# A change to a kernel

A Trainium2 kernel in raw Bass. Each change is traced through the code before it is run; then its result is given, and at the end why.

## The inputs

From the reference program:

~~~python
D_MODEL = 1024
BATCH = 1
SEQ = 256
DEPTH = 2
DEC_BATCH = 8
DEC_SEQ = 4
PAST_LEN = 2048
PAGE_SIZE = 128
D_MIX = D_MODEL
GROUP_W = D_MIX // 4
H_A = 4
HD_A = GROUP_W // H_A
CONV_W = 4
LRU_C = 8.0
H_B = 4
DK_B = GROUP_W // H_B
DV_B = GROUP_W // H_B
H_C = 4
DK_C = GROUP_W // H_C
DV_C = GROUP_W // H_C
H_D = 4
DK_D = GROUP_W // H_D
DV_D = GROUP_W // H_D
CHUNK = 64
ROPE_BASE = 10000.0
D_FF = 2816
N_EXPERTS = 8
TOP_K = 2
D_FF_EXPERT = 1408
N_DENSE = (DEPTH + 1) // 2
N_MOE = DEPTH // 2
ALPHA = (2.0 * DEPTH) ** 0.25
BETA = (8.0 * DEPTH) ** -0.25
LN_EPS = 1e-5
HEAD_EPS = 1e-6
NEG_BIG = -1e30
LB_FLOOR = 1e-30
PROJ_SIZES = (GROUP_W, GROUP_W,
              H_B * DK_B, H_B * DK_B, H_B * DV_B, H_B * DV_B, H_B, H_B,
              H_C * DK_C, H_C * DK_C, H_C * DV_C, H_C * DV_C,
              H_D * DK_D, H_D * DK_D, H_D * DV_D, H_D * DV_D)
D_IN = sum(PROJ_SIZES)
kernel_name = 'hybrid_rglru_mlstm_retnet_hgrn2_decode_step'
~~~

The reference program's inputs, by name, type and shape:

~~~text
x_prompt: float32 [1, 256, 1024]
x_sample: float32 [8, 4, 1024]
state_rglru_h: float32 [2, 8, 256]
state_rglru_conv: float32 [2, 8, 3, 256]
state_mlstm_C: float32 [2, 8, 4, 64, 64]
state_mlstm_n: float32 [2, 8, 4, 64]
state_mlstm_m: float32 [2, 8, 4]
state_ret_S: float32 [2, 8, 4, 64, 64]
state_hgrn_S: float32 [2, 8, 4, 64, 64]
w_in: float32 [2, 1024, 3592]
w_out: float32 [2, 1024, 1024]
ln_mix_g: float32 [2, 1024]
ln_mix_b: float32 [2, 1024]
ln_ffn_g: float32 [2, 1024]
ln_ffn_b: float32 [2, 1024]
conv_w: float32 [2, 4, 256]
conv_b: float32 [2, 256]
lru_wr: float32 [2, 4, 64, 64]
lru_br: float32 [2, 256]
lru_wi: float32 [2, 4, 64, 64]
lru_bi: float32 [2, 256]
lru_lambda: float32 [2, 256]
mlstm_bi: float32 [2, 4]
mlstm_bf: float32 [2, 4]
mlstm_norm_g: float32 [2, 256]
ret_norm_g: float32 [2, 256]
hgrn_lb: float32 [2, 256]
hgrn_norm_g: float32 [2, 256]
ffn_w1: float32 [1, 1024, 2816]
ffn_w3: float32 [1, 1024, 2816]
ffn_w2: float32 [1, 2816, 1024]
moe_router: float32 [1, 1024, 8]
moe_router_b: float32 [1, 8]
moe_w1: float32 [1, 8, 1024, 1408]
moe_w3: float32 [1, 8, 1024, 1408]
moe_w2: float32 [1, 8, 1408, 1024]
~~~

## The kernel

This version passes the check below. Parts that the changes do not touch are left out, as marked.

~~~python
from contextlib import ExitStack
import numpy as np
import concourse.bass as bass
from concourse import mybir
F32 = mybir.dt.float32
U32 = mybir.dt.uint32
ALU = mybir.AluOpType
ACT = mybir.ActivationFunctionType
AX_X = mybir.AxisListType.X
P = 128
D, KT = 1024, 8
SEQ, NB, DSEQ = 256, 8, 4
NS = NB * DSEQ
T = SEQ + NS
DEPTH, GW, NH, HD = 2, 256, 4, 64
# ... lines 16 to 19 left out
NPT = 28
XA, GA, QB, KB, VB, OB, QC, KC, VC, GC, QD, FD, ID, GD = range(0, NPT, 2)
ALPHA = (2.0 * DEPTH) ** 0.25
LN_EPS, HEAD_EPS = 1e-5, 1e-6
TINY = 2.0 ** -60
WP = 3 + SEQ + NB * (3 + DSEQ)
WC = WP - 3
SC = 3 + SEQ
WS = SEQ + P + NS
LEVELS = (64, 32, 16, 8, 4, 2, 1)
NEG = -1e30
U_IN, U_OUT = (0, 33), (14, 47)
U_UP, U_DOWN, U_MOE = 18, 29, 51
CAP = 96
UP_SLOTS = ((6, 7), (0, 1))
DOWN_SLOTS = ((2, 3, 4), (8, 9, 10))
E_SLOTS = (0, 1, 6, 7, 8, 9, 10, 2, 3, 4, 5)
# ... lines 37 to 44 stand in the diff
for _name, _rows in (("ln_mix_g", 16), ("ln_mix_b", 16), ("ln_ffn_g", 16), ("ln_ffn_b", 16), ("conv_w", 16),
                     ("conv_b", 4), ("lru_br", 4), ("lru_bi", 4), ("lru_lambda", 4), ("mlstm_norm_g", 4),
                     ("ret_norm_g", 4), ("hgrn_norm_g", 4), ("hgrn_lb", 4)):
    VEC[_name] = (sum(r for _, r in VEC.values()), _rows)
NVEC = sum(r for _, r in VEC.values())
SEMAPHORES = """
# ... lines 51 to 64 stand in the diff
    def put(name, a):
        nonlocal at
        a = np.asarray(a, np.float32)
        full = np.zeros((P,) + a.shape[1:], np.float32)
# ... lines 69 to 95 left out
    lg = np.log1p(-(2.0 ** (-5.0 - np.arange(NH))))
# ... lines 97 to 120 left out
def decoder_kernel(nc, A, out, tab, where):
    with ExitStack() as ctx:
        def sb(name, shape):
            return ctx.enter_context(nc.sbuf_tensor(name, shape, F32))
        S = {n: ctx.enter_context(nc.semaphore(n)) for n in SEMAPHORES}
        full = [ctx.enter_context(nc.semaphore(f"slot_full_{i}")) for i in range(17)]
        UP = sb("up_slots", [P, 11, 2048])
        OV = sb("overlay", [P, 11264])
        TB = sb("tables", [P, tab.shape[1]])
        X = sb("x", [P, KT, T])[:, :, :]
# ... lines 131 to 133 left out
        MB = sb("mix_or_moe", [P, 8576])
        WG = sb("gate_weights", [P, KT, 8])
        LW = sb("lru_weights", [P, 2, 2, P])
# ... lines 137 to 139 left out
        SM = sb("small", [P, 640])
        LC = sb("layer_consts", [P, 16])
        RW = sb("router", [P, KT, NE])
        RB = sb("router_bias", [P, NE])
        PS = ctx.enter_context(nc.psum_tensor("ps", [P, 8, 512], F32))
        def tb(name):
            at, rows, shape = where[name]
            n = int(np.prod(shape))
            a = TB[0:rows, at:at + n]
            if len(shape) == 2:
                a = a.rearrange("p (a b) -> p a b", a=shape[0])
            return a
# ... lines 152 to 160 left out
        ident = tb("ident")
        onesc = tb("ones")
        proj = cut(OV, 0, NPT, T)
        mixed = cut(OV, NPT * T, KT, T)
        ROWS = OV[0:NH, (NPT + KT) * T:11264]
# ... lines 166 to 175 left out
        scr = UP[:, 8:11, :].rearrange("p a b -> p (a b)")
        R = [scr[:, 640 * i:640 * i + 640] for i in range(9)]
        VT = cut(MB, 0, 3, 6 * P)
        KTK = cut(MB, 2304, 2, 3, 2 * P)
        S0 = cut(MB, 3840, 3, 2 * NB * HD)
        WT = cut(MB, 6912, NH, WS)
# ... lines 182 to 194 left out
        def slot(s):
            return UP[:, s, :].rearrange("p (k n) -> p k n", k=8)
# ... lines 197 to 206 left out
        QH = sb("sample_queries", [P, 2, 2, NS])
        GE = sb("end_decay", [P, 2, 1 + NB])
        SC0 = sb("chunk_state", [P, 2, HD])
        N0S = sb("tmp_small", [P, 64])
        rli, rlf, rtmp = ROWS[:, 0:T], ROWS[:, T:2 * T], ROWS[:, 2 * T:3 * T]
        risc = ROWS[:, 3 * T:3 * T + NS]
        rb, rm = SM[0:NH, 0:T], SM[0:NH, T:2 * T]
        gsb = SM[0:8, 0:T]
        mcol = SM[:, 2 * T:2 * T + 24].rearrange("p (t k h) -> p t k h", t=3, k=2)
        A2 = {n: R[i][:, 0:2 * WP].rearrange("p (a w) -> p a w", a=2)
              for n, i in (("xc", 1), ("r", 2), ("ig", 3), ("a", 4), ("h", 5), ("om", 6))}
        xpad = R[0][:, 0:2 * WP].rearrange("p (a w) -> p a w", a=2)
        C2 = [R[i][:, 0:2 * T].rearrange("p (a t) -> p a t", a=2) for i in range(9)]
        rotmp = MB[:, 6912:6912 + 4 * T].rearrange("p (a t) -> p a t", a=4)
# ... lines 221 to 226 stand in the diff
        Y = proj[:, QC:QC + 6]
        Y_RET, Y_ML, Y_HG = 0, 2, 4
        SQ6 = proj[:, QB:QB + 6]
        SD6 = proj[:, QD:QD + 6]
        NL = len(LEVELS) + 1
# ... lines 232 to 251 left out
        def _(sp):
# ... lines 253 to 268 left out
            def refill(s, dst, src):
                sp.dma_start(dst, src).then_inc(full[s], 16)
# ... lines 271 to 273 left out
            for l in range(DEPTH):
                if l:
                    sp.wait_ge(S["g_ps"], l)
# ... lines 277 to 347 left out
        def _(pool):
# ... lines 349 to 355 left out
            for l in range(DEPTH):
# ... lines 357 to 382 left out
                def store(dst, src, **kw):
                    pool.dma_start(dst, src, **kw).then_inc(S["states_stored"], 16)
# ... lines 385 to 403 left out
        def _(pe):
            def mm(o, lhsT, rhs, start=True, stop=True):
                return pe.matmul(o, lhsT, rhs, start=start, stop=stop)
            def tr(o, src, k):
                return pe.transpose(o, src, ident[0:k, 0:k])
# ... lines 409 to 412 left out
            tr(PS[:, 1, P:P + 32], nrows[0:32, :], 32).then_inc(S["cols_ps"], 1)
# ... lines 414 to 429 left out
            def tile_out(bank, w, nk, rhs, k0=0, kend=None):
                kend = nk if kend is None else kend
                for k in range(nk):
                    last = mm(PS[:, bank, 0:T], w(k), rhs[:, k0 + k], k0 + k == 0, k0 + k == kend - 1)
# ... lines 434 to 465 stand in the diff
                    for h in range(NH):
                        r, p = rows_of(h)
                        kk, qq = proj[r:r + HD, k + p], proj[r:r + HD, q + p]
# ... lines 469 to 493 left out
                def key(buf, t, h):
                    return KTK[0:(P if t < 2 else NS), buf, t, h * HD:h * HD + HD]
                def sample_states(buf, bank):
                    for h in range(NH):
# ... lines 498 to 506 stand in the diff
                outputs(4, 1, value(1), lambda r, p, b: s0(1)[r:r + HD, p, b, :]).then_inc(S["ry_ps"], 1)
                pe.wait_ge(S["rk_done"], done)
                for h in range(NH):
                    r, p = rows_of(h)
                    o = PS[r:r + HD, 6, p * HD:p * HD + HD]
                    mm(o, key(1, 0, h), value(1)(0, h), True, False)
# ... lines 513 to 544 stand in the diff
                        .to_broadcast([HD, HD])).then_inc(S["my_ps"], 1)
                pe.wait_ge(S["mk_done"], done)
# ... lines 547 to 556 left out
                pe.wait_ge(S["mst_done"], done)
                for e in range(NL):
                    lo = 2 * (e % 2)
# ... lines 560 to 566 stand in the diff
                            last = mm(PS[:, lo + h % 2, (2 * c + p) * P:(2 * c + p) * P + P],
                                      kk[r:r + HD, p, c * P:c * P + P], qq[r:r + HD, p, c * P:c * P + P])
                        if e >= NL - 3:
# ... lines 570 to 572 left out
                pe.wait_ge(S["hk_ready"], done)
# ... lines 574 to 580 left out
                pe.wait_ge(S["hl_done"], NL * done)
# ... lines 582 to 600 left out
                pe.wait_ge(S["sq6_done"], done)
                for i in range(6):
                    last = mm(PS[:, i, 0:T], tb("headmean"), SQ6[:, i])
                last.then_inc(S["var_ps"], 1)
                pe.wait_ge(S["outc_done"], done)
# ... lines 606 to 624 stand in the diff
                    s = 2 + u
                    pe.wait_ge(full[s], 16 * ((LOADS_L1[s] if l else 0) + 1))
                    if u >= 2:
                        pe.wait_ge(S["ev_d"], D_OUT[l] + u - 1)
                    for b in range(2):
                        last = tile_out(2 * (u % 2) + b, lambda k: slot(s)[:, k, b * P:b * P + P], KT, mixed)
                    last.then_inc(S["ps"], 1)
# ... lines 632 to 635 left out
                if l == 0:
                    def up(n, h):
                        for j, s in enumerate(UP_SLOTS[h]):
                            pe.wait_ge(full[s], n * 8 + (16 * ((0, 7)[h] + 1) - 8 * h))
                            for b in range(2):
                                last = tile_out(4 * h + 2 * j + b, lambda k: slot(s)[:, k, b * P:b * P + P], KT, X)
                        last.then_inc(S["ps"], 1)
                    pe.wait_ge(S["ev_d"], D_UP)
                    with pe.Fori(0, 5) as i:
                        for h in range(2):
                            pe.wait_ge(S["ev_d"], i * 2 + (D_UP + h - 1))
                            up(i * 2 + h, h)
                    pe.wait_ge(S["ev_d"], D_UP + 9)
                    up(10, 0)
                    pe.wait_ge(S["ev_d"], D_UP + 11)
                    for m in range(4):
                        if m >= 2:
                            pe.wait_ge(S["ev_d"], D_DOWN + m - 1)
                        for j, s in enumerate(DOWN_SLOTS[m % 2]):
                            before = (1, 0)[m % 2] + m // 2
                            pe.wait_ge(full[s], 16 * (before + 1))
# ... lines 657 to 660 left out
                        last.then_inc(S["ps"], 1)
# ... lines 662 to 667 left out
            last.then_inc(S["logits_ps"], 1)
# ... lines 669 to 672 left out
            last.then_inc(S["xtk_ps"], 1)
# ... lines 674 to 730 left out
            with pe.If(dense):
                pe.wait_ge(S["gbc_done"], 1)
                with pe.Fori(0, NE) as e:
# ... lines 734 to 742 left out
                    for j in range(6):
                        pe.wait_ge(full[11 + j], e * 16 + 16)
                    for m in range(KT):
                        if m >= 2:
                            pe.wait_ge(S["moe_y"], e * KT + (m - 1))
                        tile_out(4 + m % 2, lambda k: W2[:, k, m * P:m * P + P], FT_E, hid_e).then_inc(S["dn_ps"], 1)
                    pe.wait_ge(S["dn_ps"], e * KT + KT)
                    pe.sem_inc(S["w2_used"], 1)
            with pe.Else():
                pe.wait_ge(S["gbc_done"], 1)
                for e in range(NE):
                    mm(PS[:, e, 0:T], ident[0:NE, e:e + 1].to_broadcast([NE, P]), PROW).then_inc(S["pb_ps"], 1)
                pe.wait_ge(S["sg_done"], 1)
# ... lines 756 to 766 left out
            last.then_inc(S["y_ps"], 1)
        @block.scalar
        def _(act):
            def f(o, i, fn, **kw):
                return act.activation(o, i, fn, **kw)
# ... lines 772 to 774 left out
            f(X[:, 4:8, SEQ:T], PS[:, 7, :].rearrange("p (k t) -> p k t", k=4)[:, :, 0:NS], ACT.Copy
              ).then_inc(S["ev_a"], 2)
            act.wait_ge(S["prep_e"], 1)
            f(N0S[:, 0:4], N0S[:, 0:4], ACT.Exp).then_inc(S["prep_exp"], 1)
            act.wait_ge(S["prep_s"], 1)
            f(N0S[:, 40:44], N0S[:, 40:44], ACT.Exp).then_inc(S["prep_exp"], 1)
            def layer_norm(q, l, g, b):
                for h in range(2):
                    act.wait_ge(S["ln_xc"], 2 * q + h + 1)
                    f(SQ[:, 4 * h:4 * h + 4], X[:, 4 * h:4 * h + 4], ACT.Square).then_inc(S["ln_sq"], 1)
                act.wait_ge(S["ln_var_ps"], q + 1)
                f(SDEV, PS[:, 7, 0:T], ACT.Sqrt, bias=LN_EPS).then_inc(S["ln_sd"], 1)
                act.wait_ge(S["ln_xn"], q + 1)
                for k in range(4):
                    last = f(X[:, k], X[:, k], ACT.Identity, scale=vec[g][:, KT * l + k:KT * l + k + 1],
                             bias=vec[b][:, KT * l + k:KT * l + k + 1])
# ... lines 791 to 807 stand in the diff
                        c = 2 * l + p
                        last = f(A2[name][:, p, 0:WC], PS[:, 4 + 2 * ri + p, 0:WC], ACT.Tanh, scale=0.5,
                                 bias=vec[("lru_br", "lru_bi")[ri]][:, c:c + 1])
# ... lines 811 to 855 stand in the diff
                f(SD6, PS[:, 0:6, 0:T], ACT.Sqrt, bias=HEAD_EPS).then_inc(S["sd6_done"], 1)
# ... lines 857 to 869 stand in the diff
                    def up(n, h):
                        act.wait_ge(S["ps"], n + (U_UP + 1))
                        act.wait_ge(S["ev_d"], n + (D_UP - 1))
                        f(sil[:, 2 * h:2 * h + 2], PS[:, 4 * h:4 * h + 2, 0:T], ACT.Silu).then_inc(S["sl"], 1)
# ... lines 874 to 878 left out
            act.wait_ge(S["xtk_ps"], 1)
# ... lines 880 to 884 left out
            last.then_inc(S["xtk_done"], 1)
            act.wait_ge(S["lg_ready"], 1)
            f(PR, LG, ACT.Exp).then_inc(S["pr_exp"], 1)
# ... lines 888 to 897 left out
            def gathered_expert(e, final):
                for ft in range(FT_E):
# ... lines 900 to 902 left out
                    f(sil_g[:, ft % 2], PS[:, ft % 2, 0:CAP], ACT.Silu).then_inc(S["moe_s"], 1)
                if not final:
                    tokens(e + 1)
                for h in range(2):
                    act.wait_ge(S["dn_ps"], e * 2 + (h + 1))
                    f(YTK[:, 512 * h:512 * h + 512], PS[0:CAP, 2 + h, :], ACT.Copy).then_inc(S["yt_done"], 1)
            with act.If(dense):
                with act.Fori(0, NE) as e:
                    for ft in range(FT_E):
# ... lines 912 to 914 left out
                        f(sil_e[:, ft % 2], PS[:, 2 * (ft % 2), 0:T], ACT.Silu).then_inc(S["moe_s"], 1)
# ... lines 916 to 927 left out
        def _(v):
            chain = [0]
            def link(ins):
                chain[0] += 1
                ins.then_inc(S["dve_chain"], 1)
                v.wait_ge(S["dve_chain"], chain[0])
            def sig(ins, s, n):
                ins.then_inc(s, 1)
                v.wait_ge(s, n)
            tt, ts, stt, cp = v.tensor_tensor, v.tensor_scalar, v.scalar_tensor_tensor, v.tensor_copy
            M, AD, SU, MX, MN = ALU.mult, ALU.add, ALU.subtract, ALU.max, ALU.min
# ... lines 939 to 944 left out
            cp(X[:, 0:4, SEQ:T], PS[:, 6, :].rearrange("p (k t) -> p k t", k=4)[:, :, 0:NS]).then_inc(S["ev_d"], 2)
# ... lines 946 to 954 left out
            v.wait_ge(S["prep_exp"], 2)
# ... lines 956 to 974 left out
            link(tt(d2[:, 2:4], d2[:, 0:2], d2[:, 2:4], AD))
            link(tt(d2[:, 2:4], d2[:, 2:4], d2[:, 0:2], SU))
# ... lines 977 to 984 stand in the diff
                    k = slice(4 * h, 4 * h + 4)
                    sig(tt(X[:, k], src[:, k], PS[:, 6, 0:T].unsqueeze(1).to_broadcast([P, 4, T]), SU),
                        S["ln_xc"], 2 * q + h + 1)
                v.wait_ge(S["ln_sd"], q + 1)
                link(v.reciprocal(RSTD, SDEV))
                rb4 = RSTD.unsqueeze(1).to_broadcast([P, 4, T])
                tt(X[:, 0:4], X[:, 0:4], rb4, M).then_inc(S["ln_xn"], 1)
# ... lines 992 to 996 left out
            def mix(l):
                done = l + 1
# ... lines 999 to 1004 stand in the diff
                cp(xs[:, :, :, 3:7], proj[:, XA:XA + 2, SEQ:T].rearrange("p a (b t) -> p a b t", b=NB))
                link(cp(xs[:, :, :, 0:3], STC[:, 48 * l:48 * l + 48].rearrange("p (b c w) -> p w b c", b=NB, c=3)))
                cw, cb, xc = vec["conv_w"], vec["conv_b"], A2["xc"]
                for j in range(4):
                    for p in range(2):
# ... lines 1010 to 1013 left out
                        else:
                            last = stt(xc[:, p, 0:WC], src, cw[:, c:c + 1], xc[:, p, 0:WC], M, AD)
                    if j < 3:
                        link(last)
# ... lines 1018 to 1036 stand in the diff
                tt(rtmp, rlf, tb("negstart"), AD)
                link(tt(N0S[0:NH, 48:56], rlf[:, SEQ:T:DSEQ], M0[:, l, :], AD))
                link(cp(rlf, rli))
# ... lines 1040 to 1047 left out
                tt(risc.rearrange(four, b=NB), rb[:, SEQ:T].rearrange(four, b=NB), m0b, AD)
                ts(rtmp[:, 0:SEQ], rli[:, 0:SEQ], rb[:, SEQ - 1:SEQ], None, AD)
                aend = rb[:, SEQ + DSEQ - 1:T:DSEQ].unsqueeze(2).to_broadcast([NH, NB, DSEQ])
# ... lines 1051 to 1061 stand in the diff
                    last = ts(r[:, p], r[:, p], c, c, M, AD)
                last.then_inc(S["la_ready"], 1)
                link(ts(ig, ig, 0.5, 0.5, M, AD))
                link(tt(ig, ig, xc[:, :, 0:WC], M))
# ... lines 1066 to 1084 stand in the diff
                h0 = STC[:, 96 + 16 * l:112 + 16 * l].rearrange("p (b w) -> p w b", b=NB)
                tmp = N0S[:, 0:16].rearrange("p (w b) -> p w b", w=2)
                link(tt(tmp, a[:, :, starts], h0, M))
# ... lines 1088 to 1094 left out
                v.wait_ge(S["gl_tanh"], done)
                link(ts(C2[7], C2[7], 0.5, 0.5, M, AD))
                link(tt(C2[7], C2[7], ga, M))
                tt(mixed[:, 0:2, 0:SEQ], hh[:, :, 0:SEQ], C2[7][:, :, 0:SEQ], M)
# ... lines 1099 to 1104 stand in the diff
                cp(PFIN[:, 1], PS[:, 6, 0:P].rearrange("p (a v) -> p a v", a=2))
                for p in range(2):
# ... lines 1107 to 1117 stand in the diff
                    ).then_inc(S["mw_done"], 1)
                v.wait_ge(S["mk_ps"], done)
                for t in range(3):
# ... lines 1121 to 1125 left out
                v.wait_ge(S["my_ps"], done)
# ... lines 1127 to 1140 left out
                tt(OUTC[:, 74:90].rearrange("p (b w) -> p w b", b=NB), tmp,
                   PS[:, 6, P + 8:P + 24].rearrange("p (w b) -> p w b", w=2), AD).then_inc(S["outc_done"], 1)
                for p in range(2):
# ... lines 1144 to 1171 stand in the diff
                    bv = b_[:, :, 0:w].rearrange("p a (n s) -> p a n s", s=2 * s)
                    xv = C2[7 + e % 2][:, :, 0:w].rearrange("p a (n s) -> p a n s", s=2 * s)
                    ref = bv[:, :, :, s - 1:s].to_broadcast([P, 2, w // (2 * s), 2 * s])
                    tt(xv, bv, ref, SU).then_inc(S["hx"], 1)
                def merge(e):
                    lo = 2 * (e % 2)
                    v.wait_ge(S["hl_ps"], NL * l + e + 1)
                    if l or e:
                        v.wait_ge(S["hl_done"], NL * l + e)
# ... lines 1181 to 1191 left out
                for e, s in enumerate(LEVELS):
                    if e + 1 < len(LEVELS):
                        boundary(e + 1)
                    v.wait_ge(S["hz"], len(LEVELS) * l + e + 1)
                    lo = 2 * (e % 2)
# ... lines 1197 to 1199 left out
                    v.wait_ge(S["hl_ready"], (NL - 1) * l + e + 1)
# ... lines 1201 to 1206 left out
                last.then_inc(S["hi_ready"], 1)
                merge(NL - 2)
                merge(NL - 1)
                v.wait_ge(S["hi_exp"], done)
                tt(C2[7], C2[7], q_, M)
                tt(C2[8], C2[8], k_, M).then_inc(S["hk_ready"], 1)
                v.wait_ge(S["hk_ps"], done)
                cp(KTK[:, 0, 0:2, :], PS[:, 6, :].rearrange("p (t c) -> p t c", t=2))
                cp(KTK[0:NS, 0, 2, :], PS[0:NS, 7, 0:256]).then_inc(S["hk_done"], 1)
# ... lines 1216 to 1230 left out
                v.wait_ge(S["th_done"], done)
# ... lines 1232 to 1237 left out
                v.wait_ge(S["sd6_done"], done)
                link(v.reciprocal(SD6, SD6))
                for i, g in enumerate(("ret_norm_g", "mlstm_norm_g", "hgrn_norm_g")):
                    for p in range(2):
                        y = Y[:, 2 * i + p]
                        last = stt(y, y, vec[g][:, 2 * l + p:2 * l + p + 1], SD6[:, 2 * i + p], M, M)
                link(last)
                tt(mixed[:, 2:4], Y[:, Y_ML:Y_ML + 2], TH[:, 0:2], M)
# ... lines 1246 to 1258 stand in the diff
                    x2 = X[:, 2 * u:2 * u + 2]
                    stt(x2, x2, ALPHA, PS[:, 2 * (u % 2):2 * (u % 2) + 2, 0:T], M, AD).then_inc(S["ev_d"], 1)
                v.wait_ge(S["ev_d"], D_OUT[l] + 4)
                layer_norm(2 * l, l, X, "ln_mix_g", "ln_mix_b")
                if l == 0:
                    def up(n, t0, h):
                        v.wait_ge(S["sl"], n + 1)
                        tt(hid[:, t0, :], sil[:, 2 * h:2 * h + 2], PS[:, 4 * h + 2:4 * h + 4, 0:T], M).then_inc(S["ev_d"], 1)
# ... lines 1267 to 1272 left out
                    for m in range(4):
                        v.wait_ge(S["ps"], U_DOWN + m + 1)
                        x2 = X[:, 2 * m:2 * m + 2]
                        stt(x2, x2, ALPHA, PS[:, 2 * (m % 2):2 * (m % 2) + 2, 0:T], M, AD).then_inc(S["ev_d"], 1)
                    v.wait_ge(S["ev_d"], D_DOWN + 4)
# ... lines 1278 to 1281 left out
            v.wait_ge(S["logits_ps"], 1)
# ... lines 1283 to 1292 left out
            v.wait_ge(S["pr_exp"], 1)
# ... lines 1294 to 1364 left out
                v.sem_inc(S["moe_sum"], 1)
# ... lines 1366 to 1401 left out
~~~

## The check

Each version is built for the chip and then run in the instruction-level simulator with its race detector on. The run must end, and the outputs must be finite and agree with the reference within bounds. A version can fail by a data race, a semaphore race, a deadlock, NaN or inf, wrong values, a read of memory that it has not written, or a refusal by the build. The simulator fills memory that was never written with NaN and refuses most reads of bytes that still belong to an earlier tile. The race detector takes semaphore waits and drains, with what follows from them, as order. Queue order serves between TensorE's matmuls and transposes, except in the row-tile case below; on another engine it does not order a compute instruction's write after an earlier compute instruction's read, whatever the distance. It also counts as data races, when nothing orders them, two engines on one PSUM bank and 32-partition quadrant, reads included; two matmuls from different row tiles of one tiling mode into one bank and quadrant; and two Pool instructions in which different Q7 cores both read or both write the same 16 partitions, the cores being counted from each operand's start partition. A wait on an engine's compute instruction covers its earlier compute instructions. Most reads of SBUF or PSUM bytes last written under another tensor's name are refused, padding included.

## Change 1, to the kernel above

~~~diff
--- before.py
+++ after.py
@@ -37,8 +37,8 @@
 LOADS_MOE = (19, 19, 4, 4, 4, 2, 6, 6, 2, 2, 2) + (0,) * 6
 LOADS_L1 = (12, 12, 3, 3, 3, 1, 6, 6, 2, 2, 2)
 A_IN = (2, 16)
-D_IN, D_OUT = (2, 35), (16, 49)
-D_UP, D_DOWN = 20, 31
+D_OUT = (2, 21)
+D_UP, D_DOWN = 6, 17
 N_INPUTS = 13 + 3 + 3
 STORES = 3 * 3 + 2 + 6
 VEC = {}
@@ -51,14 +51,14 @@
 tables_in inputs_in g_ps gate_weights_in ps mixed_ready moe_up x_ready_d x_ready_a w2_used y_rows_a
 y_rows_d y_stored small_in lru_zeroed lru_ps lru_in states_stored s0_in vm_r vm_m vm_h v_tok a_done
 rot_done rst_ps hl_ps rst_done mst_done hst_done orow_done cols_ps x_ps ln_mean_ps ln_sq ln_var_ps
-ev_a ev_d v_ps g_sb gif_ps swap_ps xc_ready li_done rs_ps lru_read rk_ps rw_done ry_ps rk_done
-mrow_done mcol_ps ry_done mb_ps ma_ps me_done ms_ps mcol_done mk_ps mw_done mq_done mb_done my_ps
+ev_a me_done v_ps rs_ps rk_ps rw_done ry_ps rk_done ry_done ms_ps mk_ps mw_done mq_done my_ps
 mk_done mst_ps my_done hl_ready hl_done hk_ready hk_ps hk_done hc_ps hc_done hy_ps hst_ps mean_ps
-sq6_done var_ps outc_done centered orow_ps logits_ps xtk_ps gates_done gt_ps slots_done xtk_done
+sq6_done var_ps outc_done centered orow_ps ev_d g_sb gif_ps xc_ready li_done mrow_done lru_read
+mcol_ps mb_ps mb_done mcol_done swap_ps ma_ps logits_ps xtk_ps gates_done gt_ps slots_done xtk_done
 pt_ps flag_ready gbc_ps sel_ready ga_ps xe_done moe_h dn_ps yt_done sc_ev sc_ps gbc_done moe_y pb_ps
-sg_done moe_sum y_ps prep_e prep_exp prep_s ln_xc ln_sd ln_xn mz act_chain m_ln gl_sq gl_in gl_tanh
-la_ready a_exp om_ready a_sqrt m_rows hf_ready hf_exp hg_ready hq_tanh hg_ln hx hz hi_ready hi_exp
-th_done sd6_done sl lg_ready pr_exp moe_s dve_chain ye_ready moe_g
+sg_done moe_sum y_ps prep_e prep_exp prep_s ln_xc ln_sd ln_xn gl_sq mz act_chain m_ln gl_in gl_tanh
+m_rows la_ready a_exp om_ready a_sqrt hf_ready hf_exp hg_ready hq_tanh hg_ln th_done hx hz hi_ready
+hi_exp sd6_done sl lg_ready pr_exp moe_s dve_chain ye_ready moe_g
 """.split()
 def shape_tables():
     parts, where, at = [], {}, 0
@@ -221,6 +221,7 @@
         Vm = scr[0:NS, 0:4 * NB * HD].rearrange("p (h b v) -> p h b v", h=NH, b=NB)
         E = scr[:, 3840:3840 + NH * WS].rearrange("p (h w) -> p h w", h=NH)
         embc = R[4][:, 0:640].rearrange("p (a w) -> p a w", a=2)
+        k_hg, q_hg, lg_hg, b_hg = proj[:, FD:FD + 2], mixed[:, 6:8], proj[:, GA:GA + 2], proj[:, XA:XA + 2]
         TH = scr[:, 2560:2560 + 6 * T].rearrange("p (a t) -> p a t", a=6)
         AT = WT.rearrange("p h w -> p (h w)")[:, 0:1024].rearrange("p (c h i) -> p c h i", c=2, h=NH)
         ATs = WT.rearrange("p h w -> p (h w)")[0:NS, 1024:1024 + NH * NS].rearrange("p (h i) -> p h i", h=NH)
@@ -434,32 +435,14 @@
                 return last
             def mix(l):
                 done = l + 1
-                pe.wait_ge(S["gate_weights_in"], 16 * done)
-                for k in range(KT):
-                    last = mm(PS[0:8, 6, 0:T], WG[:, k, :], X[:, k], k == 0, k == KT - 1)
-                last.then_inc(S["g_ps"], 1)
                 pe.wait_ge(S["ev_a"], A_IN[l] + 14)
-                pe.wait_ge(S["ev_d"], D_IN[l] + 14)
+                pe.wait_ge(S["me_done"], done)
                 for t in range(3):
                     n = P if t < 2 else NS
                     for i, tile in enumerate((VB, VB + 1, VC, VC + 1, ID, ID + 1)):
                         last = tr(PS[0:n, 2 * t + i // 3, (i % 3) * P:(i % 3) * P + P],
                                   proj[:, tile, t * P:t * P + n], P)
                 last.then_inc(S["v_ps"], 1)
-                pe.wait_ge(S["g_sb"], done)
-                mm(PS[0:NH, 7, 0:T], ident[0:8, 0:NH], gsb)
-                mm(PS[0:NH, 6, 0:T], ident[0:8, NH:8], gsb).then_inc(S["gif_ps"], 1)
-                pe.wait_ge(S["v_tok"], done)
-                for i in range(4):
-                    last = mm(PS[:, i, 0:T], tb("swap"), proj[:, QC + i])
-                last.then_inc(S["swap_ps"], 1)
-                pe.wait_ge(S["xc_ready"], done)
-                pe.wait_ge(S["lru_in"], 64 * done)
-                pe.wait_ge(S["li_done"], done)
-                for ri in range(2):
-                    for p in range(2):
-                        last = mm(PS[:, 4 + 2 * ri + p, 0:WC], LW[:, ri, p, :], A2["xc"][:, p, 0:WC])
-                last.then_inc(S["lru_ps"], 1)
                 def rows_of(h):
                     return HD * (h % 2), h // 2
                 def scores(q, k, ready):
@@ -498,9 +481,8 @@
                         r, p = rows_of(h)
                         last = mm(PS[r:r + HD, bank + p, :], key(buf, 2, h), Vm[:, h].rearrange("p b v -> p (b v)"))
                     return last
-                pe.wait_ge(S["rot_done"], done)
+                pe.wait_ge(S["v_tok"], done)
                 scores(QC, KC, S["rs_ps"])
-                pe.wait_ge(S["lru_read"], done)
                 keys(lambda p: proj[:, KC + p], S["rk_ps"])
                 pe.wait_ge(S["rw_done"], done)
                 pe.wait_ge(S["s0_in"], 96 * done)
@@ -513,32 +495,13 @@
                     mm(o, key(1, 1, h), value(1)(1, h), False, True)
                 pe.wait_ge(S["vm_r"], done)
                 sample_states(1, 0).then_inc(S["rst_ps"], 1)
-                pe.wait_ge(S["mrow_done"], done)
-                for t in range(3):
-                    n = P if t < 2 else NS
-                    for k, row in enumerate((rli, rtmp)):
-                        last = tr(PS[0:n, 7, t * 8 + k * 4:t * 8 + k * 4 + 4], row[:, t * P:t * P + n], NH)
-                last.then_inc(S["mcol_ps"], 1)
                 pe.wait_ge(S["ry_done"], done)
-                for p in range(2):
-                    mm(PS[:, 4 + p, 0:T], tb("selpair")[:, p], rlf)
-                    last = mm(PS[:, 4 + p, T:T + NS], tb("selpair")[:, p], risc)
-                last.then_inc(S["mb_ps"], 1)
                 pe.wait_ge(S["rst_done"], done)
-                for h in range(NH):
-                    sel = ident[0:NH, h:h + 1].to_broadcast([NH, P])
-                    mm(PS[:, h, 0:WS], ident, tb("causal"), True, False)
-                    mm(PS[:, h, 0:SEQ], sel, rb[:, 0:SEQ], False, False)
-                    mm(PS[:, h, SEQ:SEQ + P], sel, rb[:, P:SEQ], False, False)
-                    last = mm(PS[:, h, SEQ + P:WS], sel, rb[:, SEQ:T], False, True)
-                last.then_inc(S["ma_ps"], 1)
-                pe.wait_ge(S["me_done"], done)
                 scores(QB, KB, S["ms_ps"])
-                pe.wait_ge(S["mcol_done"], done)
+                pe.wait_ge(S["rk_done"], done)
                 keys(lambda p: proj[:, KB + p], S["mk_ps"])
                 pe.wait_ge(S["mw_done"], done)
                 pe.wait_ge(S["mq_done"], done)
-                pe.wait_ge(S["mb_done"], done)
                 outputs(4, 0, value(0), lambda r, p, b: s0(0)[r:r + HD, p, b, :])
                 outputs(0, 0, lambda t, h: onesc[0:(P if t < 2 else NS), 0:HD],
                         lambda r, p, b: STC[r:r + HD, 128 + 16 * l + 2 * b + p:129 + 16 * l + 2 * b + p]
@@ -560,7 +523,7 @@
                     pe.wait_ge(S["hl_ready"], (NL - 1) * l + min(e + 1, NL - 1))
                     if e >= 2:
                         pe.wait_ge(S["hl_done"], NL * l + e - 1)
-                    qq, kk = (C2[lo], C2[lo + 1]) if e < NL - 1 else (C2[5], C2[4])
+                    qq, kk = (C2[lo], C2[lo + 1]) if e < NL - 1 else (q_hg, k_hg)
                     for h in range(NH):
                         r, p = rows_of(h)
                         for c in range(2):
@@ -606,19 +569,69 @@
                 pe.wait_ge(S["centered"], done)
                 tr(PS[0:90, 6, 0:P], OUTC[:, 0:90], P).then_inc(S["orow_ps"], 1)
             for l in range(DEPTH):
+                done = l + 1
                 pe.wait_ge(S["ev_a"], A_IN[l])
-                pe.wait_ge(S["ev_d"], D_IN[l])
+                pe.wait_ge(S["ev_d"], D_OUT[l])
                 if l:
                     pe.wait_ge(S["x_ready_a"], 2 * l)
                     pe.wait_ge(S["x_ready_d"], 2 * l)
-                with pe.Fori(0, 7) as i:
+                def panel(i, h):
+                    pe.wait_ge(full[h], i * 16 + 16 * ((LOADS_L1[h] if l else 0) + 1))
+                    pe.wait_ge(S["ev_a"], i * 2 + (A_IN[l] + h - 1))
+                    for b in range(2):
+                        last = tile_out(2 * h + b, lambda k: slot(h)[:, k, b * P:b * P + P], KT, X)
+                    last.then_inc(S["ps"], 1)
+                pe.wait_ge(S["gate_weights_in"], 16 * done)
+                for k in range(KT):
+                    last = mm(PS[0:8, 6, 0:T], WG[:, k, :], X[:, k], k == 0, k == KT - 1)
+                last.then_inc(S["g_ps"], 1)
+                panel(0, 0)
+                panel(0, 1)
+                pe.wait_ge(S["g_sb"], done)
+                mm(PS[0:NH, 7, 0:T], ident[0:8, 0:NH], gsb)
+                mm(PS[0:NH, 6, 0:T], ident[0:8, NH:8], gsb).then_inc(S["gif_ps"], 1)
+                panel(1, 0)
+                panel(1, 1)
+                pe.wait_ge(S["xc_ready"], done)
+                pe.wait_ge(S["lru_in"], 64 * done)
+                pe.wait_ge(S["li_done"], done)
+                for ri in range(2):
+                    for p in range(2):
+                        last = mm(PS[:, 4 + 2 * ri + p, 0:WC], LW[:, ri, p, :], A2["xc"][:, p, 0:WC])
+                last.then_inc(S["lru_ps"], 1)
+                with pe.Fori(2, 4) as i:
                     for h in range(2):
-                        pe.wait_ge(full[h], i * 16 + 16 * ((LOADS_L1[h] if l else 0) + 1))
-                        pe.wait_ge(S["ev_a"], i * 2 + (A_IN[l] + h - 1))
-                        pe.wait_ge(S["ev_d"], i * 2 + (D_IN[l] + h - 1))
-                        for b in range(2):
-                            last = tile_out(2 * h + b, lambda k: slot(h)[:, k, b * P:b * P + P], KT, X)
-                        last.then_inc(S["ps"], 1)
+                        panel(i, h)
+                pe.wait_ge(S["mrow_done"], done)
+                pe.wait_ge(S["lru_read"], done)
+                for t in range(3):
+                    n = P if t < 2 else NS
+                    for k, row in enumerate((rli, rtmp)):
+                        last = tr(PS[0:n, 7, t * 8 + k * 4:t * 8 + k * 4 + 4], row[:, t * P:t * P + n], NH)
+                last.then_inc(S["mcol_ps"], 1)
+                for p in range(2):
+                    mm(PS[:, 4 + p, 0:T], tb("selpair")[:, p], rlf)
+                    last = mm(PS[:, 4 + p, T:T + NS], tb("selpair")[:, p], risc)
+                last.then_inc(S["mb_ps"], 1)
+                panel(4, 0)
+                panel(4, 1)
+                pe.wait_ge(S["mb_done"], done)
+                pe.wait_ge(S["mcol_done"], done)
+                for i in range(4):
+                    last = mm(PS[:, 4 + i, 0:T], tb("swap"), proj[:, QC + i])
+                last.then_inc(S["swap_ps"], 1)
+                panel(5, 0)
+                panel(5, 1)
+                pe.wait_ge(S["rot_done"], done)
+                for h in range(NH):
+                    sel = ident[0:NH, h:h + 1].to_broadcast([NH, P])
+                    mm(PS[:, 4 + h, 0:WS], ident, tb("causal"), True, False)
+                    mm(PS[:, 4 + h, 0:SEQ], sel, rb[:, 0:SEQ], False, False)
+                    mm(PS[:, 4 + h, SEQ:SEQ + P], sel, rb[:, P:SEQ], False, False)
+                    last = mm(PS[:, 4 + h, SEQ + P:WS], sel, rb[:, SEQ:T], False, True)
+                last.then_inc(S["ma_ps"], 1)
+                panel(6, 0)
+                panel(6, 1)
                 mix(l)
                 pe.wait_ge(S["mixed_ready"], l + 1)
                 for u in range(4):
@@ -791,17 +804,20 @@
                 last.then_inc(S["x_ready_a"], 1)
             def mix(l):
                 done = l + 1
-                act.wait_ge(S["v_ps"], done)
-                for t in range(3):
-                    n = P if t < 2 else NS
-                    for i in range(2):
-                        last = f(VT[0:n, t, 384 * i:384 * i + 384], PS[0:n, 2 * t + i, 0:384], ACT.Copy)
-                last.then_inc(S["v_tok"], 1)
+                def panel(i, h):
+                    act.wait_ge(S["ps"], i * 2 + (U_IN[l] + h + 1))
+                    f(proj[:, bass.ds(i * 4 + 2 * h, 2), :], PS[:, 2 * h:2 * h + 2, 0:T], ACT.Copy
+                      ).then_inc(S["ev_a"], 1)
+                panel(0, 0)
+                panel(0, 1)
+                act.wait_ge(S["ev_a"], A_IN[l] + 2)
+                f(C2[7], proj[:, GA:GA + 2], ACT.Square).then_inc(S["gl_sq"], 1)
+                panel(1, 0)
                 act.wait_ge(S["mz"], done)
                 f(rtmp, rtmp, ACT.Exp, scale=-1.0).then_inc(S["act_chain"], 1)
                 act.wait_ge(S["act_chain"], done)
                 f(rtmp, rtmp, ACT.Ln, bias=1.0).then_inc(S["m_ln"], 1)
-                f(C2[7], proj[:, GA:GA + 2], ACT.Square).then_inc(S["gl_sq"], 1)
+                panel(1, 1)
                 act.wait_ge(S["lru_ps"], done)
                 for ri, name in enumerate(("r", "ig")):
                     for p in range(2):
@@ -811,45 +827,62 @@
                 last.then_inc(S["lru_read"], 1)
                 act.wait_ge(S["gl_in"], done)
                 f(C2[7], C2[7], ACT.Tanh).then_inc(S["gl_tanh"], 1)
-                act.wait_ge(S["la_ready"], done)
-                f(A2["a"][:, :, 0:WC], A2["r"][:, :, 0:WC], ACT.Exp)
-                f(A2["h"][:, :, 0:WC], A2["r"][:, :, 0:WC], ACT.Tanh).then_inc(S["a_exp"], 1)
-                act.wait_ge(S["om_ready"], done)
-                f(A2["om"][:, :, 0:WC], A2["om"][:, :, 0:WC], ACT.Sqrt, scale=-1.0).then_inc(S["a_sqrt"], 1)
+                panel(2, 0)
                 act.wait_ge(S["m_rows"], done)
                 f(rlf, rm, ACT.Exp, scale=-1.0)
                 f(risc, risc, ACT.Exp)
                 f(rtmp, rtmp, ACT.Exp).then_inc(S["mrow_done"], 1)
+                act.wait_ge(S["la_ready"], done)
+                f(A2["a"][:, :, 0:WC], A2["r"][:, :, 0:WC], ACT.Exp)
+                f(A2["h"][:, :, 0:WC], A2["r"][:, :, 0:WC], ACT.Tanh).then_inc(S["a_exp"], 1)
+                panel(2, 1)
+                act.wait_ge(S["om_ready"], done)
+                f(A2["om"][:, :, 0:WC], A2["om"][:, :, 0:WC], ACT.Sqrt, scale=-1.0).then_inc(S["a_sqrt"], 1)
+                panel(3, 0)
+                panel(3, 1)
                 act.wait_ge(S["mb_ps"], done)
                 act.wait_ge(S["a_done"], done)
                 f(embc, PS[:, 4:6, 0:T + NS], ACT.Copy).then_inc(S["mb_done"], 1)
+                panel(4, 0)
+                panel(4, 1)
+                panel(5, 0)
+                panel(5, 1)
+                act.wait_ge(S["hf_ready"], done)
+                f(k_hg, k_hg, ACT.Exp).then_inc(S["hf_exp"], 1)
                 act.wait_ge(S["ma_ps"], done)
                 act.wait_ge(S["mcol_done"], done)
                 for h in range(NH):
-                    f(E[:, h, 0:SEQ], PS[:, h, 0:SEQ], ACT.Exp, bias=mcol[:, 0, 0, h:h + 1])
-                    f(E[:, h, SEQ:SEQ + P], PS[:, h, SEQ:SEQ + P], ACT.Exp, bias=mcol[:, 1, 0, h:h + 1])
-                    last = f(E[0:NS, h, SEQ + P:WS], PS[0:NS, h, SEQ + P:WS], ACT.Exp, bias=mcol[0:NS, 2, 0, h:h + 1])
+                    f(E[:, h, 0:SEQ], PS[:, 4 + h, 0:SEQ], ACT.Exp, bias=mcol[:, 0, 0, h:h + 1])
+                    f(E[:, h, SEQ:SEQ + P], PS[:, 4 + h, SEQ:SEQ + P], ACT.Exp, bias=mcol[:, 1, 0, h:h + 1])
+                    last = f(E[0:NS, h, SEQ + P:WS], PS[0:NS, 4 + h, SEQ + P:WS], ACT.Exp,
+                             bias=mcol[0:NS, 2, 0, h:h + 1])
                 last.then_inc(S["me_done"], 1)
-                act.wait_ge(S["hf_ready"], done)
-                f(C2[4], C2[4], ACT.Exp).then_inc(S["hf_exp"], 1)
+                panel(6, 0)
                 act.wait_ge(S["hg_ready"], done)
-                f(C2[5], proj[:, QD:QD + 2], ACT.Tanh, scale=0.5).then_inc(S["hq_tanh"], 1)
-                f(C2[7], C2[7], ACT.Ln)
-                f(C2[8], C2[8], ACT.Ln).then_inc(S["hg_ln"], 1)
+                f(q_hg, proj[:, QD:QD + 2], ACT.Tanh, scale=0.5).then_inc(S["hq_tanh"], 1)
+                f(lg_hg, lg_hg, ACT.Ln)
+                f(b_hg, b_hg, ACT.Ln).then_inc(S["hg_ln"], 1)
+                panel(6, 1)
+                act.wait_ge(S["v_ps"], done)
+                for t in range(3):
+                    n = P if t < 2 else NS
+                    for i in range(2):
+                        last = f(VT[0:n, t, 384 * i:384 * i + 384], PS[0:n, 2 * t + i, 0:384], ACT.Copy)
+                last.then_inc(S["v_tok"], 1)
+                act.wait_ge(S["mst_done"], done)
+                for i, tile in enumerate((OB, GC, GD)):
+                    last = f(TH[:, 2 * i:2 * i + 2], proj[:, tile:tile + 2], ACT.Tanh, scale=0.5)
+                last.then_inc(S["th_done"], 1)
                 for e, s in enumerate(LEVELS):
                     act.wait_ge(S["hx"], len(LEVELS) * l + e + 1)
                     left, right = level_view(C2[7 + e % 2], s)
                     f(right, right, ACT.Exp)
                     f(left, left, ACT.Exp, scale=-1.0).then_inc(S["hz"], 1)
                 act.wait_ge(S["hi_ready"], done)
-                f(C2[7], C2[6], ACT.Exp)
+                f(C2[7], b_hg, ACT.Exp)
                 f(C2[8], C2[8], ACT.Exp)
-                f(GE[:, :, 0:1], C2[6][:, :, SEQ - 1:SEQ], ACT.Exp)
-                f(GE[:, :, 1:1 + NB], C2[6][:, :, SEQ + DSEQ - 1:T:DSEQ], ACT.Exp).then_inc(S["hi_exp"], 1)
-                act.wait_ge(S["hk_ready"], done)
-                for i, tile in enumerate((OB, GC, GD)):
-                    last = f(TH[:, 2 * i:2 * i + 2], proj[:, tile:tile + 2], ACT.Tanh, scale=0.5)
-                last.then_inc(S["th_done"], 1)
+                f(GE[:, :, 0:1], b_hg[:, :, SEQ - 1:SEQ], ACT.Exp)
+                f(GE[:, :, 1:1 + NB], b_hg[:, :, SEQ + DSEQ - 1:T:DSEQ], ACT.Exp).then_inc(S["hi_exp"], 1)
                 act.wait_ge(S["centered"], done)
                 f(SQ6, Y, ACT.Square).then_inc(S["sq6_done"], 1)
                 act.wait_ge(S["var_ps"], done)
@@ -857,13 +890,6 @@
                 act.wait_ge(S["orow_ps"], done)
                 f(OROW[0:90, :], PS[0:90, 6, 0:P], ACT.Copy).then_inc(S["orow_done"], 1)
             for l in range(DEPTH):
-                with act.Fori(0, 7) as i:
-                    for h in range(2):
-                        act.wait_ge(S["ps"], i * 2 + (U_IN[l] + h + 1))
-                        f(proj[:, bass.ds(i * 4 + 2 * h, 1), :], PS[:, 2 * h:2 * h + 1, 0:T], ACT.Copy
-                          ).then_inc(S["ev_a"], 1)
-                act.wait_ge(S["ev_a"], A_IN[l] + 14)
-                act.wait_ge(S["ev_d"], D_IN[l] + 14)
                 mix(l)
                 layer_norm(2 * l, l, "ln_mix_g", "ln_mix_b")
                 if l == 0:
@@ -977,8 +1003,7 @@
             link(tt(d2[:, 0:2], d2[:, 0:2], d2[:, 0:2], SU))
             ts(LC[:, 4:8], d2, 1e-30, None, MX)
             link(ts(LC[:, 8:12], d2, -1.0, 1.0, M, AD))
-            v.memset(SM[:, :], 0.0).then_inc(S["dve_chain"], 1)
-            chain[0] += 1
+            link(v.memset(SM[:, :], 0.0))
             def layer_norm(q, l, src, g, b):
                 v.wait_ge(S["ln_mean_ps"], q + 1)
                 for h in range(2):
@@ -999,6 +1024,9 @@
                 if l:
                     v.wait_ge(S["orow_ps"], l)
                     v.wait_ge(S["states_stored"], 16 * STORES * l)
+                v.wait_ge(S["g_ps"], done)
+                cp(gsb, PS[0:8, 6, 0:T]).then_inc(S["g_sb"], 1)
+                v.wait_ge(S["ev_a"], A_IN[l] + 1)
                 xs = xpad[:, :, SC:WP].rearrange("p a (b s) -> p a b s", b=NB)
                 v.memset(xpad[:, :, 0:3], 0.0)
                 cp(xpad[:, :, 3:SC], proj[:, XA:XA + 2, 0:SEQ])
@@ -1018,19 +1046,16 @@
                 last.then_inc(S["xc_ready"], 1)
                 cp(OUTC[:, 0:6].rearrange("p (c w) -> p w c", c=3), xpad[:, :, SEQ:SEQ + 3])
                 cp(OUTC[:, 6:54].rearrange("p (b c w) -> p w b c", b=NB, c=3), xs[:, :, :, 4:7])
-                v.wait_ge(S["g_ps"], done)
-                cp(gsb, PS[0:8, 6, 0:T]).then_inc(S["g_sb"], 1)
                 v.wait_ge(S["gif_ps"], done)
                 v.wait_ge(S["small_in"], 80)
                 ts(rli, PS[0:NH, 7, 0:T], GB[:, 0, l:l + 1], None, AD)
                 sig(ts(rlf, PS[0:NH, 6, 0:T], GB[:, 1, l:l + 1], None, AD), S["li_done"], done)
                 stt(rtmp, rlf, -1.0, rlf, M, MX).then_inc(S["mz"], 1)
-                v.wait_ge(S["swap_ps"], done)
-                qk = proj[:, QC:QC + 4]
-                tt(rotmp, PS[:, 0:4, 0:T], tb("sin").unsqueeze(1).to_broadcast([P, 4, T]), M)
-                link(tt(qk, qk, tb("cos").unsqueeze(1).to_broadcast([P, 4, T]), M))
-                sig(tt(qk, qk, rotmp, AD), S["rot_done"], done)
-                link(tt(QH[:, 1], qk[:, 0:2, SEQ:T], tb("retinter"), M))
+                ga = proj[:, GA:GA + 2]
+                v.wait_ge(S["gl_sq"], done)
+                c0 = 0.7978845608028654
+                link(ts(C2[7], C2[7], 0.044715 * c0, c0, M, AD))
+                tt(C2[7], C2[7], ga, M).then_inc(S["gl_in"], 1)
                 v.wait_ge(S["m_ln"], done)
                 link(stt(rlf, rlf, 0.0, rtmp, MN, SU))
                 v.tensor_tensor_scan(rb, tb("keep256"), rlf, 0.0, M, AD)
@@ -1051,11 +1076,6 @@
                 tt(rtmp[:, SEQ:T].rearrange(four, b=NB), rli[:, SEQ:T].rearrange(four, b=NB), aend, AD
                    ).then_inc(S["m_rows"], 1)
                 r, ig, a, hh, om = (A2[n][:, :, 0:WC] for n in ("r", "ig", "a", "h", "om"))
-                ga = proj[:, GA:GA + 2]
-                v.wait_ge(S["gl_sq"], done)
-                c0 = 0.7978845608028654
-                link(ts(C2[7], C2[7], 0.044715 * c0, c0, M, AD))
-                tt(C2[7], C2[7], ga, M).then_inc(S["gl_in"], 1)
                 v.wait_ge(S["lru_read"], done)
                 for p in range(2):
                     c = LC[:, 2 * l + p:2 * l + p + 1]
@@ -1066,19 +1086,6 @@
                 v.wait_ge(S["a_exp"], done)
                 link(tt(om, a, a, M))
                 stt(om, om, 1.0, hh, AD, M).then_inc(S["om_ready"], 1)
-                v.wait_ge(S["rs_ps"], done)
-                rd = tb("retdecay")
-                tt(WT[:, :, 0:SEQ + P], PS[:, 0:4, 0:SEQ + P], rd[:, :, 0:SEQ + P], M)
-                tt(WT[0:NS, :, SEQ + P:WS], PS[0:NS, 0:4, SEQ + P:WS], rd[0:NS, :, SEQ + P:WS], M
-                   ).then_inc(S["rw_done"], 1)
-                v.wait_ge(S["rk_ps"], done)
-                kw = tb("retkeyw")
-                for t in range(3):
-                    n = P if t < 2 else NS
-                    last = tt(KTK[0:n, 1, t, :].rearrange("p (h d) -> p h d", h=NH),
-                              PS[0:n, 6 + t // 2, (t % 2) * 256:(t % 2) * 256 + 256].rearrange("p (h d) -> p h d", h=NH),
-                              kw[0:n, t].unsqueeze(2).to_broadcast([n, NH, HD]), M)
-                last.then_inc(S["rk_done"], 1)
                 v.wait_ge(S["a_sqrt"], done)
                 link(tt(ig, ig, om, M))
                 starts = slice(SC, WC, 3 + DSEQ)
@@ -1099,6 +1106,51 @@
                 tt(mixed[:, 0:2, SEQ:T].rearrange("p a (b t) -> p a b t", b=NB),
                    A2["h"][:, :, SC:WP].rearrange("p a (b s) -> p a b s", b=NB)[:, :, :, 0:DSEQ],
                    C2[7][:, :, SEQ:T].rearrange("p a (b t) -> p a b t", b=NB), M).then_inc(S["a_done"], 1)
+                v.wait_ge(S["mcol_ps"], done)
+                cp(mcol[:, 0:2], PS[:, 7, 0:16].rearrange("p (t k h) -> p t k h", t=2, k=2))
+                sig(cp(mcol[0:NS, 2], PS[0:NS, 7, 16:24].rearrange("p (k h) -> p k h", k=2)), S["mcol_done"], done)
+                v.wait_ge(S["mb_done"], done)
+                tt(QH[:, 0], proj[:, QB:QB + 2, SEQ:T], embc[:, :, T:T + NS], M).then_inc(S["mq_done"], 1)
+                v.wait_ge(S["swap_ps"], done)
+                qk = proj[:, QC:QC + 4]
+                tt(rotmp, PS[:, 4:8, 0:T], tb("sin").unsqueeze(1).to_broadcast([P, 4, T]), M)
+                link(tt(qk, qk, tb("cos").unsqueeze(1).to_broadcast([P, 4, T]), M))
+                sig(tt(qk, qk, rotmp, AD), S["rot_done"], done)
+                link(tt(QH[:, 1], qk[:, 0:2, SEQ:T], tb("retinter"), M))
+                k_, q_, b_, lg = k_hg, q_hg, b_hg, lg_hg
+                v.wait_ge(S["ev_a"], A_IN[l] + 12)
+                ts(k_, k_, -1.0, 80.0, M, MN).then_inc(S["hf_ready"], 1)
+                v.wait_ge(S["hf_exp"], done)
+                link(ts(b_, k_, 1.0, None, AD))
+                link(v.reciprocal(b_, b_))
+                for p in range(2):
+                    c = 2 * l + p
+                    link(stt(k_[:, p], k_[:, p], LC[:, 8 + c:9 + c], b_[:, p], M, M))
+                    last = ts(b_[:, p], b_[:, p], LC[:, 8 + c:9 + c], LC[:, 4 + c:5 + c], M, AD)
+                link(last)
+                ts(lg, b_, TINY, None, MX)
+                ts(b_, b_, TINY, 1.0 / TINY, MN, M).then_inc(S["hg_ready"], 1)
+                v.wait_ge(S["hq_tanh"], done)
+                link(ts(q_, q_, 0.5, 0.5, M, AD))
+                link(tt(q_, q_, proj[:, QD:QD + 2], M))
+                v.wait_ge(S["hg_ln"], done)
+                link(tt(lg, lg, b_, AD))
+                for p in range(2):
+                    last = v.tensor_tensor_scan(b_[:, p], tb("keep128"), lg[:, p], 0.0, M, AD)
+                link(last)
+                v.wait_ge(S["rs_ps"], done)
+                rd = tb("retdecay")
+                tt(WT[:, :, 0:SEQ + P], PS[:, 0:4, 0:SEQ + P], rd[:, :, 0:SEQ + P], M)
+                tt(WT[0:NS, :, SEQ + P:WS], PS[0:NS, 0:4, SEQ + P:WS], rd[0:NS, :, SEQ + P:WS], M
+                   ).then_inc(S["rw_done"], 1)
+                v.wait_ge(S["rk_ps"], done)
+                kw = tb("retkeyw")
+                for t in range(3):
+                    n = P if t < 2 else NS
+                    last = tt(KTK[0:n, 1, t, :].rearrange("p (h d) -> p h d", h=NH),
+                              PS[0:n, 6 + t // 2, (t % 2) * 256:(t % 2) * 256 + 256].rearrange("p (h d) -> p h d", h=NH),
+                              kw[0:n, t].unsqueeze(2).to_broadcast([n, NH, HD]), M)
+                last.then_inc(S["rk_done"], 1)
                 v.wait_ge(S["ry_ps"], done)
                 cp(Y[:, Y_RET:Y_RET + 2], PS[:, 4:6, 0:T]).then_inc(S["ry_done"], 1)
                 v.wait_ge(S["rst_ps"], done)
@@ -1107,11 +1159,6 @@
                     st = S0[:, 1, 512 * p:512 * p + 512]
                     last = stt(st, st, tb("retstate")[:, p:p + 1], PS[:, p, :], M, AD)
                 last.then_inc(S["rst_done"], 1)
-                v.wait_ge(S["mcol_ps"], done)
-                cp(mcol[:, 0:2], PS[:, 7, 0:16].rearrange("p (t k h) -> p t k h", t=2, k=2))
-                sig(cp(mcol[0:NS, 2], PS[0:NS, 7, 16:24].rearrange("p (k h) -> p k h", k=2)), S["mcol_done"], done)
-                v.wait_ge(S["mb_done"], done)
-                tt(QH[:, 0], proj[:, QB:QB + 2, SEQ:T], embc[:, :, T:T + NS], M).then_inc(S["mq_done"], 1)
                 v.wait_ge(S["ms_ps"], done)
                 stt(WT[:, :, 0:SEQ + P], PS[:, 0:4, 0:SEQ + P], HD ** -0.5, E[:, :, 0:SEQ + P], M, M)
                 stt(WT[0:NS, :, SEQ + P:WS], PS[0:NS, 0:4, SEQ + P:WS], HD ** -0.5, E[0:NS, :, SEQ + P:WS], M, M
@@ -1144,28 +1191,8 @@
                     st = S0[:, 0, 512 * p:512 * p + 512]
                     last = tt(st, st, PS[:, 2 + p, :], AD)
                 last.then_inc(S["mst_done"], 1)
-                k_, q_, b_ = C2[4], C2[5], C2[6]
-                ts(k_, proj[:, FD:FD + 2], -1.0, 80.0, M, MN).then_inc(S["hf_ready"], 1)
-                v.memset(scr[:, 0:2560], 0.0)
+                v.memset(scr[:, 0:2304], 0.0)
                 link(v.memset(MB[:, 6912:8576], 0.0))
-                v.wait_ge(S["hf_exp"], done)
-                link(ts(q_, k_, 1.0, None, AD))
-                link(v.reciprocal(q_, q_))
-                for p in range(2):
-                    c = 2 * l + p
-                    link(stt(k_[:, p], k_[:, p], LC[:, 8 + c:9 + c], q_[:, p], M, M))
-                    last = ts(q_[:, p], q_[:, p], LC[:, 8 + c:9 + c], LC[:, 4 + c:5 + c], M, AD)
-                link(last)
-                ts(C2[7], q_, TINY, None, MX)
-                ts(C2[8], q_, TINY, 1.0 / TINY, MN, M).then_inc(S["hg_ready"], 1)
-                v.wait_ge(S["hq_tanh"], done)
-                link(ts(q_, q_, 0.5, 0.5, M, AD))
-                link(tt(q_, q_, proj[:, QD:QD + 2], M))
-                v.wait_ge(S["hg_ln"], done)
-                link(tt(C2[7], C2[7], C2[8], AD))
-                for p in range(2):
-                    last = v.tensor_tensor_scan(b_[:, p], tb("keep128"), C2[7][:, p], 0.0, M, AD)
-                link(last)
                 def boundary(e):
                     s = LEVELS[e]
                     w = SEQ if s >= DSEQ else T
@@ -1246,13 +1273,6 @@
                 tt(mixed[:, 4:6], Y[:, Y_RET:Y_RET + 2], TH[:, 2:4], M)
                 tt(mixed[:, 6:8], Y[:, Y_HG:Y_HG + 2], TH[:, 4:6], M).then_inc(S["mixed_ready"], 1)
             for l in range(DEPTH):
-                with v.Fori(0, 7) as i:
-                    for h in range(2):
-                        v.wait_ge(S["ps"], i * 2 + (U_IN[l] + h + 1))
-                        cp(proj[:, bass.ds(i * 4 + (2 * h + 1), 1), :], PS[:, 2 * h + 1:2 * h + 2, 0:T]
-                           ).then_inc(S["ev_d"], 1)
-                v.wait_ge(S["ev_d"], D_IN[l] + 14)
-                v.wait_ge(S["ev_a"], A_IN[l] + 14)
                 mix(l)
                 for u in range(4):
                     v.wait_ge(S["ps"], U_OUT[l] + u + 1)
~~~

### Trace

1. The diff, in order.
 - Constants: `D_IN` goes; `D_OUT = (2, 21)`, `D_UP, D_DOWN = 6, 17`. `SEMAPHORES` is reordered.
 - New views: `k_hg` (proj FD, tiles 22-23), `q_hg` (mixed 6-7), `lg_hg` (proj GA, 2-3), `b_hg` (proj XA, 0-1).
 - PE: gif, LRU, mcol/mb, swap and ma matmuls move between input panels, the gate matmuls ahead of them. Swap and ma use banks 4-7, panels banks 0-3.
 - ACT: evacuates every panel, two tiles each. The LRU, row, E and HGRN work interleaves. TH moves behind `mst_done`.
 - DVE: the panel loop goes, `gsb` comes first, rotation moves down and HGRN preparation moves up. The `scr` memset shrinks from 2560 to 2304 columns, and the `SM` memset is linked.

2. Do the counts hold? `ev_d` starts at 2. Four output units give 6 = `D_UP`, eleven ups give 17 = `D_DOWN`, and four downs give 21 = `D_OUT[1]`. `ev_a` starts at 2, and 14 panels give 16 = `A_IN[1]`. These agree.

3. Panel reuse: `pe.wait_ge(S["ev_a"], i * 2 + (A_IN[l] + h - 1))`. Panel (1,0) in layer 0 waits 3, which is panel (0,0) evacuated. Panel (3,1) waits 8, which is six evacuations, through (2,1). Panel (6,1) waits 14, through (5,1). `pe.Fori(2, 4)` covers i = 2 and 3, as `Fori(0, 5)` followed by `up(10, 0)` shows an exclusive end. ACT writes tiles 4i+2h and 4i+2h+1, ending at 26-27. No tile is skipped.

4. Is there a cycle among the three queues?
 - PE gif needs `g_sb`, which DVE gives before its `ev_a` wait. LRU needs `xc_ready` (after panel (0,0)) and `li_done` (after gif).
 - ACT holds panel (1,1) behind `mz` and `m_ln`; `mz` needs gif, panel (0,0)'s evacuation and `small_in`. `lru_ps` needs panel (1,1) only as a PSUM write.
 - ACT `m_rows` needs DVE after `m_ln`. `la_ready` needs `lru_read`, already given. `om_ready` follows `a_exp`.
 - PE mcol/mb needs `mrow_done`, and panel (3,1) needs ACT panel (2,1); both come. ACT `mb_done` needs `mb_ps` and `a_done`.
 - Swap, rotation, `hf_ready` (`ev_a` at A_IN+12), ma, `me_done`, panel (6,0), `hg_ready`, panel (6,1), `v_ps` then follow in that order. No cycle appears.

5. Banks 4-7: LRU writes follow `li_done`, DVE's reads of 6 and 7. Mcol and mb follow `lru_read`. Swap follows `mb_done` (ACT reads 4-5) and `mcol_done` (DVE reads 7). Ma follows `rot_done`, after DVE's `tt(rotmp, PS[:, 4:8, 0:T], ...)`. The v transposes use banks 0-5 and wait `me_done` and 14 evacuations. Panels touch only 0-3, so no bank and quadrant is met by two engines.

6. Are swap's inputs ready? Panel (4,1) has waited `ev_a` A_IN+8, so tiles 0-15 are written, QC and KC at 12-15 included. `QH[:, 0]` reads QB after `mb_done`, which ACT gives after panel (1,0)'s completion has been waited through PE. `act.wait_ge(S["ev_a"], A_IN[l] + 2)` covers Square on GA.

7. TH occupies scr 2560-4288, overlapping embc and the start of E at 3840. DVE's E reads give `mw_done`, before `mst_done`; embc's first read gives `mq_done`, and its later reads also come before `mst_done`. ACT writes TH after `mst_done`. The level buffers are `C2[0..3]` (up to 2496) and `C2[7..8]` (from 4480), clear of TH.

8. The memset now ends at 2304 while `C2[3]` ends at 2496. Are columns 2304-2496 unwritten? `A2["ig"]` is R[3], 1920 to 2550, and its second half is written over 2235-2547, so the bytes hold finite values. Whether the merge masks every entry they reach lies in lines left out; no NaN follows from the printed lines.

9. HGRN moved buffers. Ordering into them: DVE waits `ev_a` A_IN+12, so FD and QD are present. XA was read by `xpad` copies followed by links; GA's ACT read is behind `gl_sq` and DVE's reads are behind later links. Those earlier reads are ordered before the first writes of `b_` and `lg`.

10. Inside the chain: `link(ts(b_, k_, 1.0, None, AD))`, then `link(v.reciprocal(b_, b_))`. In the loop, `link(stt(k_[:, p], ..., b_[:, p], M, M))` reads b_ and is waited before `last = ts(b_[:, p], b_[:, p], ...)` overwrites it. `link(last)` closes the loop.

11. Next come `ts(lg, b_, TINY, None, MX)` and `ts(b_, b_, TINY, 1.0 / TINY, MN, M).then_inc(S["hg_ready"], 1)`. The first reads both tiles of proj XA and writes GA; it has no increment and no wait. The second writes both tiles of XA. Formerly the second wrote `C2[8]` and only read `q_`, so both instructions were readers of the source. With `b_hg` as source and destination, the pair becomes a write after an earlier read on VectorE.

12. Does something order that pair? No `link`, `sig`, `wait_ge` or drain stands between them; `hg_ready` is on the second, and its consumer is ACT. The Trainium skill's VectorE page says the pipeline DRAIN is a start-to-start gap and not a data-visibility fence. The check's detector does not accept queue order off TensorE for a write after an earlier read. The two accesses cover identical bytes, on both layers and every schedule.

13. Remaining places. ACT's `f(lg_hg, ...)` and `f(b_hg, ...)` take distinct buffers, after `hg_ready`, which covers DVE's earlier instruction. `q_hg` is written by ACT and read by DVE after `hq_tanh`. The scan reads `lg` after a link and writes `b_` after the linked add that read it. WT follows rotmp's last read, waited by `rot_done`. These close.

14. Weighing: the counters, banks and queue order hold together. The shortened memset is uncertain but finite. The certain fault is the unwaited read of `b_` by the `lg` line followed at once by the in-place write of `b_`. It is first met in layer 0, before any output exists. The forecast is that the race detector reports a write-after-read conflict on VectorE over proj tiles 0-1.

Verdict before the run: it fails with a data race (chance of passing: 6 in 100).

### Result

The version passed the check.

## Why change 1 passed

A near version failed with a data race:

~~~text
RaceCondition: Single-core race (core 0)
WRITE(small) without proper synchronization with prior op WRITE(small) which is DVE instruction #47, but this WRITE is only synchronized with DVE instructions through #46.
Prior Instruction I-4198 : DVE Memset wait:S[dve_chain]>=37 out=[dt.float32@small_set:[[640, 128], [1, 640]]] mode=Const constant=0  update:S[dve_chain]++1
Current Instruction I-4200 : DVE TensorCopy wait:S[g_ps]>=1 out=[dt.float32@small_set:[[640, 8], [1, 288]]] in=[dt.float32@ps_set+3072:[[4096, 8], [1, 288]]]  update:S[g_sb]++1
~~~

From that version to this one:

~~~diff
--- before.py
+++ after.py
@@ -1004,6 +1004,5 @@
             ts(LC[:, 4:8], d2, 1e-30, None, MX)
             link(ts(LC[:, 8:12], d2, -1.0, 1.0, M, AD))
-            v.memset(SM[:, :], 0.0).then_inc(S["dve_chain"], 1)
-            chain[0] += 1
+            link(v.memset(SM[:, :], 0.0))
             def layer_norm(q, l, src, g, b):
                 v.wait_ge(S["ln_mean_ps"], q + 1)
~~~

The easiest place to break was the gate copy, now first on VectorE in `mix`: `cp(gsb, PS[0:8, 6, 0:T]).then_inc(S["g_sb"], 1)`. It writes `SM[0:8, 0:T]`, which the set-up code has just cleared with a memset. In the old order `link(cp(xs[:, :, :, 0:3], ...))` and later links came between; each waits for a `dve_chain` value beyond the memset's, so the memset was covered. The change moves the copy ahead of them, and in layer 0 only `v.wait_ge(S["g_ps"], done)` stands between the memset and it, which orders TensorE's bank 6 and not the memset.

`link(v.memset(SM[:, :], 0.0))` restores the order by waiting for the memset's own increment. The near version kept `v.memset(SM[:, :], 0.0).then_inc(S["dve_chain"], 1)` and `chain[0] += 1`, an increment without a wait. Its message names that pair: Memset I-4198 (DVE #47) and TensorCopy I-4200 writing `small`, synchronized only through #46. The rule, from the check and the message, is that two VectorE writes to the same bytes need a wait or an explicit drain between them; an increment alone gives no order.

The counters `A_IN`, `D_OUT`, `D_UP`, `D_DOWN` and the bank handovers of steps 2 to 5 also hold.

The trace in hindsight. Steps 12 and 14 failed; step 11 only describes the pair, and correctly. Step 14, on the ground given in step 12, called `ts(lg, b_, TINY, None, MX)` followed by `ts(b_, b_, TINY, 1.0 / TINY, MN, M)` a certain reported race. The pair is printed as described, with no wait between, yet the detector accepted it. The check's wording that queue order does not serve a write after an earlier read points the other way, and neither the pass nor the near message says why this pair is exempt. The DRAIN warning cited in step 12 is about a read after a write, so it did not support a fault in the reverse order. A run on a chip: not run.

The deciding place was only listed in step 1 ("the `SM` memset is linked") and never traced. Asking which access of `SM` follows the memset once `cp(gsb, ...)` is first would have shown why the edit was needed: `gsb` is `SM[0:8, 0:T]`, and no other wait on the chain stands between the memset and it in layer 0.

To carry over. When an instruction is moved to the front of a VectorE sequence, find the last write to its output bytes and check that a wait or an explicit drain, not only an increment, still stands between them; the links it used to follow may have been the protection.
